# A change to a kernel

A Trainium2 kernel in Tile. Each change is traced through the code before it is run; then its result is given, and at the end why.

## The inputs

From the reference program:

~~~python
D_MODEL = 1024
BATCH = 1
SEQ = 512
DEPTH = 2
DEC_BATCH = 8
DEC_SEQ = 16
PAST_LEN = 256
CHUNK = 64
Q_BLOCK = 128
N_MEM = 256
EPS = 1e-6
FOX_HEADS = 16
FOX_HEAD_DIM = D_MODEL // FOX_HEADS
FOX_WIDTH = FOX_HEADS * FOX_HEAD_DIM
FOX_IN = 3 * FOX_WIDTH + FOX_HEADS + FOX_WIDTH
FOX_SCALE = FOX_HEAD_DIM ** -0.5
MLA_HEADS = 16
MLA_NOPE = 64
MLA_ROPE = 32
MLA_V = 64
MLA_Q_LORA = 384
MLA_KV_LORA = 256
MLA_DOWN = MLA_Q_LORA + MLA_KV_LORA + MLA_ROPE
MLA_SCALE = (MLA_NOPE + MLA_ROPE) ** -0.5
ROPE_THETA = 10000.0
X_HEADS = 4
X_HEAD_DIM = D_MODEL // X_HEADS
X_WIDTH = X_HEADS * X_HEAD_DIM
X_SCALE = X_HEAD_DIM ** -0.5
D_FF = ((8 * D_MODEL + 3 * 256 - 1) // (3 * 256)) * 256
N_FOX = (DEPTH + 1) // 2
N_MLA = DEPTH // 2
kernel_name = "fox_mla_streaming_encoder_step"
_drawn_inputs = setup_inputs
def setup_inputs(seed: int = 0) -> dict:
    key = jax.random.key(seed)
    ks = iter(jax.random.split(key, 40))
    f32 = jnp.float32
    def nrm(shape, scale=1.0):
        return jax.random.normal(next(ks), shape, f32) * scale
    def gain(shape):
        return 1.0 + 0.05 * nrm(shape)
    d = D_MODEL
    return {
        "x_prompt": nrm((BATCH, SEQ, d)),
        "x_sample": nrm((DEC_BATCH, DEC_SEQ, d)),
        "mem_prompt": nrm((BATCH, N_MEM, d)),
        "cache_fox_k": nrm((N_FOX, DEC_BATCH, PAST_LEN, FOX_HEADS, FOX_HEAD_DIM)),
        "cache_fox_v": nrm((N_FOX, DEC_BATCH, PAST_LEN, FOX_HEADS, FOX_HEAD_DIM)),
        "cache_fox_logf": jax.nn.log_sigmoid(3.0 + 0.5 * nrm((N_FOX, DEC_BATCH, PAST_LEN, FOX_HEADS))),
        "cache_mla_ckv": nrm((N_MLA, DEC_BATCH, PAST_LEN, MLA_KV_LORA)),
        "cache_mla_krope": nrm((N_MLA, DEC_BATCH, PAST_LEN, MLA_ROPE)),
        "cache_mem_k": nrm((DEPTH, DEC_BATCH, N_MEM, X_HEADS, X_HEAD_DIM)),
        "cache_mem_v": nrm((DEPTH, DEC_BATCH, N_MEM, X_HEADS, X_HEAD_DIM)),
        "g_mix": gain((DEPTH, d)),
        "g_cross": gain((DEPTH, d)),
        "g_mem": gain((DEPTH, d)),
        "g_ffn": gain((DEPTH, d)),
        "g_final": gain((d,)),
        "w_fox_in": nrm((N_FOX, d, FOX_IN), d ** -0.5),
        "b_fox_f": 3.0 + 0.5 * nrm((N_FOX, FOX_HEADS)),
        "w_fox_out": nrm((N_FOX, FOX_WIDTH, d), FOX_WIDTH ** -0.5),
        "w_mla_a": nrm((N_MLA, d, MLA_DOWN), d ** -0.5),
        "g_mla_q": gain((N_MLA, MLA_Q_LORA)),
        "g_mla_kv": gain((N_MLA, MLA_KV_LORA)),
        "w_mla_qb": nrm((N_MLA, MLA_Q_LORA, MLA_HEADS * (MLA_NOPE + MLA_ROPE)), MLA_Q_LORA ** -0.5),
        "w_mla_kvb": nrm((N_MLA, MLA_KV_LORA, MLA_HEADS * (MLA_NOPE + MLA_V)), MLA_KV_LORA ** -0.5),
        "w_mla_out": nrm((N_MLA, MLA_HEADS * MLA_V, d), (MLA_HEADS * MLA_V) ** -0.5),
        "w_x_q": nrm((DEPTH, d, X_WIDTH), d ** -0.5),
        "w_x_kv": nrm((DEPTH, d, 2 * X_WIDTH), d ** -0.5),
        "w_x_o": nrm((DEPTH, X_WIDTH, d), X_WIDTH ** -0.5),
        "w_ffn_gu": nrm((DEPTH, d, 2 * D_FF), d ** -0.5),
        "w_ffn_down": nrm((DEPTH, D_FF, d), D_FF ** -0.5),
    }
def setup_inputs(seed=0):
    import zlib
    import numpy as np
    out = dict(_drawn_inputs(seed))
    spreads = {}
    factors = {'cache_fox_logf': 6.866, 'g_cross': 7.211, 'g_mla_q': 8.0}
    for name, (base, spread) in spreads.items():
        noise = np.random.default_rng([zlib.crc32(name.encode()), seed]).standard_normal(out[name].shape)
        drawn = base * np.exp(spread * noise) if base else spread * noise
        out[name] = __import__('jax').numpy.asarray(drawn.astype(out[name].dtype))
    for name, factor in factors.items():
        out[name] = (out[name] * factor).astype(out[name].dtype)
    return out
~~~

## The kernel

This version passes the check below. Parts that the changes do not touch are left out, as marked.

~~~python
from contextlib import ExitStack
import numpy as np
import concourse.bass as bass
import concourse.tile as tile
from concourse import mybir
from concourse._compat import with_exitstack
F32 = mybir.dt.float32
F32R = mybir.dt.float32r
BF16 = mybir.dt.bfloat16
AF = mybir.ActivationFunctionType
ALU = mybir.AluOpType
AX = mybir.AxisListType
PSUM = bass.MemoryType.PSUM
DRAM = bass.MemoryType.DRAM
P = 128
D = 1024
KD = D // P
NP = 512
NT = 640
TT = NT // P
HALF = NT // 2
B = 8
TS = 16
PAST = 256
# ... lines 25 to 28 left out
ROPE = 32
QKD = NOPE + ROPE
QL = 384
KVL = 256
DOWN = QL + KVL + ROPE
NMEM = 256
XD = 256
# ... lines 36 to 42 left out
C_ID = 0
C_TRI = 128
# ... lines 45 to 61 left out
    half = ROPE // 2
# ... lines 63 to 71 left out
def fox_mla_kernel(ctx: ExitStack, tc: tile.TileContext, I, O):
    nc = tc.nc
    V, A, G, S, T = nc.vector, nc.scalar, nc.gpsimd, nc.sync, nc.tensor
# ... lines 75 to 79 left out
    drp = ctx.enter_context(tc.tile_pool(name="drp", bufs=1, space=DRAM))
# ... lines 81 to 84 left out
    ident = cst[:, C_ID:C_TRI]
# ... lines 86 to 112 left out
    def psum_t():
        return pat.tile([P, 512], F32, tag="t", name="ps_t", bufs=2)
# ... lines 115 to 121 left out
        for c0, c1, src in srcs:
# ... lines 123 to 128 left out
    class Weight:
# ... lines 130 to 132 left out
        def get(self, which, k):
            for n, hi, lo in self.parts:
                if k < n:
                    return (lo if which else hi)[:, k, :]
                k -= n
    def load_w(cols, k0=0, kt=KD, per=4):
        parts = []
        n = max(c1 for _, c1, _ in cols)
        k = 0
        while k < kt:
            m = min(per, kt - k)
            srcs = []
            for c0, c1, src in cols:
                sv = src[(k0 + k) * P:(k0 + k + m) * P, :].rearrange("(k p) n -> p k n", p=P)
                srcs.append((c0, c1, sv))
            hi, lo = split_unit(srcs, m, n)
            parts.append((m, hi, lo))
            k += m
        return Weight(parts)
    PASSES = ((0, 0), (0, 1), (1, 0))
    def ws_ops(w, wc, acts, ac, kt):
        return [(w.get(wi, k)[:, wc], acts[ai][:, k, ac]) for wi, ai in PASSES for k in range(kt)]
    def as_ops(acts, ac, w, wc, kt):
        ops, k0 = [], 0
# ... lines 157 to 160 left out
    def gemm(ops, n, done, parts=1):
        st = {}
        def step(i):
            def run():
                if i == 0:
                    st["ps"], st["ops"] = psum_mm(), ops()
                m = len(st["ops"])
                for j in range(m * i // parts, m * (i + 1) // parts):
                    l, r = st["ops"][j]
                    T.matmul(st["ps"][:, 0:n], lhsT=l, rhs=r, start=(j == 0), stop=(j == m - 1))
                if i == parts - 1:
                    done(st["ps"])
            return run
        return [step(i) for i in range(parts)]
# ... lines 175 to 181 left out
    def evac_split(hi, lo, ps, scale=None):
        if scale is None:
            A.copy(hi, ps)
            V.tensor_tensor(lo, ps, hi.bitcast(F32), ALU.subtract)
        else:
            A.activation(hi, ps, AF.Copy, scale=scale)
            V.scalar_tensor_tensor(lo, ps, scale, hi.bitcast(F32), ALU.mult, ALU.subtract)
    def sumsq(h, x_ap, n):
        ss = small.tile([P, 1], F32, tag="ss", name="ss")
        A.activation(h, x_ap, AF.Square, scale=float(np.float32(n ** -0.5)), accum_out=ss)
# ... lines 192 to 236 left out
    def out_norm(out_tile, g_row, cls=None):
        nx = (cls or Norm)(g_row)
        if cls is not None:
            for t in range(TT):
                out_tile(t)
                if t:
                    nx.n2(t - 1)
                    nx.xt(t - 1)
                nx.n1(t)
            for half in range(2):
                nx.n2(TT - 1, slice(half * 512, (half + 1) * 512))
                nx.xt(TT - 1, slice(half * 512, (half + 1) * 512))
            return None
        for t in range(TT):
            out_tile(t)
            if t >= 2:
                nx.xt(t - 2)
            if t >= 1:
                nx.n2(t - 1)
            nx.n1(t)
        def rest():
            nx.xt(TT - 2)
            nx.n2(TT - 1)
        return nx, [rest, lambda: nx.xt(TT - 1)]
# ... lines 261 to 263 left out
    def out_tile(acts, w, t, kt, cols=None):
        ac = slice(t * P, (t + 1) * P) if cols is None else cols
        L = []
        for half in range(2):
            L += gemm(lambda half=half: as_ops(acts(), ac, w(), slice(half * 512, (half + 1) * 512), kt),
# ... lines 269 to 274 left out
    kvd = [drp.tile([2, NMEM, D], F32, name=f"kvd{l}") for l in range(2)]
    def mem_list(l, pool):
        w_kv = I["w_x_kv"][l]
        mem = I["mem_prompt"][0].rearrange("(t p) d -> t p d", p=P)
# ... lines 279 to 281 left out
        def gains():
            d["gb"] = npool.tile([P, D], F32, tag="gb", name="gb", bufs=1)
            S.dma_start(d["gb"], I["g_mem"][l].partition_broadcast(P))
            d["mT"] = [hpool.tile([P, KD, NMEM], F32R, tag=f"hT{i}{l}", name=f"mT{i}", bufs=1) for i in range(2)]
        def norm(t):
# ... lines 287 to 290 left out
            to_T(h, d["mT"], t * P, KD)
        groups = [[gains, lambda: norm(0), lambda: norm(1)]]
        for h in range(4):
            for i in range(2):
                c0 = i * D + h * XD
                u = {}
                def load(u=u, c0=c0):
                    u["w"] = load_w([(0, XD, w_kv[:, c0:c0 + XD])])
                    u["row"] = pool().tile([P, 2, XD], F32, tag="mrow", name="mrow", bufs=2)
                def store(u=u, i=i, h=h):
                    S.dma_start(outs[i][:, :, h * XD:(h + 1) * XD], u["row"])
                    S.dma_start(kvd[l][i].rearrange("(t p) n -> p t n", p=P)[:, :, h * XD:(h + 1) * XD], u["row"])
                L = [load]
                for t in range(2):
                    L += gemm(lambda u=u, t=t: as_ops(d["mT"], slice(t * P, (t + 1) * P), u["w"], slice(0, XD), KD),
                              XD, lambda ps, u=u, t=t: A.copy(u["row"][:, t, :], ps[:, 0:XD]), parts=2)
                groups.append(L + [store])
        return groups
# ... lines 309 to 315 stand in the diff
        kso = O["fox_k_s"][0].rearrange("b t h d -> (b t) (h d)")
        vso = O["fox_v_s"][0].rearrange("b t h d -> (b t) (h d)")
        with ExitStack() as st:
            fp = st.enter_context(tc.tile_pool(name="fox", bufs=2, reuse_waits="tile"))
            bfb = fp.tile([P, NH], F32, name="bfb", bufs=1)
            z = fp.tile([P, TT, NH], F32, name="z", bufs=1)
            cq = fp.tile([P, TT - 1, NH], F32, name="cq", bufs=1)
            ckd = drp.tile([NH, NP], F32, name="ckd")
            csd = drp.tile([P, KS], F32, name="csd")
            lfd = drp.tile([P, NH], F32, name="lfd")
            Qbd = [fp.tile([P, B, 32], F32, name=f"Qbd{i}", bufs=1) for i in range(2)]
            def pw_tile():
                return fp.tile([P, NP], F32, tag="pw", name="pw", bufs=4)
            def pt_tile():
                return fp.tile([P, NP], F32, tag="PT", name="PT", bufs=3)
            def logf_list():
# ... lines 332 to 349 left out
                def cum():
                    lf = d["lf"]
                    pc = psum_t()
# ... lines 353 to 357 left out
                    pt = psum_t()
                    for t in range(TT - 1):
                        T.transpose(out=pt[0:NH, t * P:(t + 1) * P], in_=cq[:, t, :], identity=ident)
                    ckT = pt_tile()
                    A.copy(ckT[0:NH], pt[0:NH, :])
                    S.dma_start(ckd, ckT[0:NH])
                def past():
# ... lines 365 to 367 left out
                    ps = psum_t()
                    for tt in range(3):
                        r = P if tt < 2 else TS
                        if tt < 2:
                            cl = buf[:, (1 + tt) * P:(2 + tt) * P].rearrange("p (b h) -> p b h", h=NH)
                            S.dma_start(cl, I["cache_fox_logf"][0, :, tt * P:(tt + 1) * P, :].rearrange("b t h -> t b h"))
                        else:
                            cl = nl
                        ct = fp.tile([P, P], F32, tag="osb", name="osb", bufs=1)
                        V.tensor_copy(ct[0:r].rearrange("p (c b h) -> p c b h", b=B, h=2),
                                      cl.rearrange("p b (c h) -> p c b h", h=2))
                        T.transpose(out=ps[:, tt * P:tt * P + r], in_=ct[0:r], identity=ident[0:r, 0:r])
# ... lines 380 to 383 left out
            vs, ks, qs_, sg, oTs = {}, {}, {}, {}, {}
            load_x(0)
            S.dma_start(cst, I["consts"])
            nx = Norm(I["g_mix"][0])
            def v_list(g):
                c0 = 256 * g
                vn = 272 if g == 0 else 256
                d = {}
                def load():
                    vcols = [(0, 256, w_in[:, 2048 + c0:2048 + c0 + 256])]
                    if g == 0:
                        vcols.append((256, 272, w_in[:, 3072:3088]))
                    d["w"] = load_w(vcols, per=3 if g == 0 else 4)
                    vs[g] = fp.tile([P, TT, 256], F32, tag="vsb", name="vsb")
                def done(ps, t):
                    if g == 0:
                        V.tensor_tensor(z[:, t, :], ps[:, 256:272], bfb, ALU.add)
                    A.copy(vs[g][:, t, :], ps[:, 0:256])
# ... lines 402 to 410 left out
            def k_list(g):
                c0 = 256 * g
                d = {}
                def load():
                    d["w"] = load_w([(0, 256, w_in[:, 1024 + c0:1024 + c0 + 256])])
                    d["row"] = fp.tile([P, TT, 256], F32, tag="krow", name="krow", bufs=1)
# ... lines 417 to 419 left out
                def tr(j):
                    cs_ = slice(j * P, (j + 1) * P)
                    kT = [fp.tile([P, NP], F32R, tag=f"kT{i}", name=f"kT{i}", bufs=3) for i in range(2)]
# ... lines 423 to 436 left out
            def q_list(pr):
                c0 = P * pr
                Q = Qbd[pr % 2]
                d = {}
                def load_q():
                    d["q"] = load_w([(0, P, w_in[:, c0:c0 + P])], per=8)
                    qT = [fp.tile([P, NP], F32R, tag=f"qT{i}", name=f"qT{i}", bufs=2) for i in range(2)]
                    qs_[pr] = (qT, Q)
                def load_g():
                    d["g"] = load_w([(0, P, w_in[:, 3088 + c0:3088 + c0 + P])], per=8)
                    sg[pr] = fp.tile([P, NT], F32, tag="sig", name="sig", bufs=2)
                def done_q(ps, half):
                    qT = qs_[pr][0]
                    n = HALF if half == 0 else NP - HALF
                    evac_split(qT[0][:, half * HALF:half * HALF + n], qT[1][:, half * HALF:half * HALF + n],
                               ps[:, 0:n], FOX_SCALE)
                    if half == 1:
                        for hh in range(2):
                            A.activation(Q[64 * hh:64 * hh + 64, :, TS * hh:TS * hh + TS],
                                         ps[64 * hh:64 * hh + 64, n:HALF].rearrange("p (b t) -> p b t", t=TS),
                                         AF.Copy, scale=FOX_SCALE)
                def done_g(ps, half):
                    A.activation(sg[pr][:, half * HALF:(half + 1) * HALF], ps[:, 0:HALF], AF.Exp, scale=-1.0)
                def sig():
                    A.activation(sg[pr], sg[pr], AF.Ln, bias=1.0)
                    A.activation(sg[pr], sg[pr], AF.Exp, scale=-1.0)
                L = []
                for ld, nm, dn in ((load_q, "q", done_q), (load_g, "g", done_g)):
                    L.append(ld)
                    for half in range(2):
                        L += gemm(lambda nm=nm, half=half: ws_ops(d[nm], slice(0, P), nx.T,
                                                                  slice(half * HALF, (half + 1) * HALF), KD),
                                  HALF, lambda ps, dn=dn, half=half: dn(ps, half), parts=3)
                return L + [sig]
            def prompt_list(pr):
                g, j = divmod(pr, 2)
                d = {}
                def load():
                    d["ck"] = []
                    for hh in range(2):
                        cb = fp.tile([P, NP], F32, tag="ckb", name="ckb", bufs=4)
                        S.dma_start(cb, ckd[2 * pr + hh].partition_broadcast(P))
                        d["ck"].append(cb)
                def scores(qt):
                    n = P * (qt + 1)
                    qs = slice(qt * P, (qt + 1) * P)
                    kT, qT = ks[pr][0], qs_[pr][0]
                    d["pw"] = []
                    for hh in range(2):
# ... lines 486 to 488 left out
                        G.tensor_scalar(pw[:, 0:n], d["ck"][hh][:, 0:n], -1.0, cq[:, qt, h:h + 1], ALU.mult, ALU.add)
# ... lines 490 to 492 left out
                        mm3(sp[:, 0:n], [q[rs, qs] for q in qT], [k[rs, 0:n] for k in kT])
# ... lines 494 to 499 left out
                        d["pw"].append(pw)
                def trans(qt):
                    n = P * (qt + 1)
                    d["PT"] = []
                    for hh in range(2):
                        pt = psum_t()
                        for kt in range(qt + 1):
                            T.transpose(out=pt[:, kt * P:(kt + 1) * P], in_=d["pw"][hh][:, kt * P:(kt + 1) * P],
                                        identity=ident)
# ... lines 509 to 511 left out
                        else:
                            A.copy(PTt[:, 0:n], pt[:, 0:n])
                        d["PT"].append(PTt)
                def values(qt):
                    qs = slice(qt * P, (qt + 1) * P)
                    op = psum_o()
                    for kt in range(qt + 1):
                        for hh in range(2):
                            T.matmul(op[64 * hh:64 * hh + 64, 0:P],
                                     lhsT=vs[g][:, kt, j * P + 64 * hh:j * P + 64 * hh + 64],
                                     rhs=d["PT"][hh][:, kt * P:(kt + 1) * P], start=(kt == 0), stop=(kt == qt))
                    V.tensor_tensor(sg[pr][:, qs], op[:, 0:P], sg[pr][:, qs], ALU.mult)
                L = [load]
                for qt in reversed(range(TT - 1)):
                    L += [lambda qt=qt: scores(qt), lambda qt=qt: trans(qt), lambda qt=qt: values(qt)]
                return L
            def sample_list(pr):
                g, j = divmod(pr, 2)
# ... lines 530 to 552 stand in the diff
                    r0 = 16 * pr + 8 * bq
                    S.dma_start(pw[:, 0:KS], csd[r0:r0 + 8].unsqueeze(1).broadcast_to([8, TS, KS]))
                    jk = small.tile([P, TS], F32, tag="jk", name="jk")
                    cqs = small.tile([P, 1], F32, tag="cqs", name="cqs")
                    V.tensor_tensor_reduce(out=jk, in0=pw[:, PAST:KS], in1=eye16, scale=1.0, scalar=0.0,
                                           op0=ALU.mult, op1=ALU.add, accum_out=cqs)
                    G.tensor_scalar(pw[:, 0:KS], pw[:, 0:KS], -1.0, cqs, ALU.mult, ALU.add)
                    G.tensor_tensor(pw[:, PAST:KS], pw[:, PAST:KS], cm16, ALU.add)
                    sp = psum_s()
                    for b in range(4):
                        T.matmul(sp[32 * b:32 * b + 32, 0:KS], lhsT=Q[:, 4 * bq + b, :], rhs=d["KT"][:, b, :],
# ... lines 564 to 570 left out
                    bm = cst[:, C_BM + P * bq:C_BM + P * (bq + 1)]
                    V.tensor_tensor(pw[:, 272:400].rearrange("p (b t) -> p b t", t=TS),
                                    pw[:, PAST:KS].unsqueeze(1).broadcast_to([P, B, TS]),
                                    bm.rearrange("p (b t) -> p b t", t=TS), ALU.mult)
                def trans():
                    pt = psum_t()
                    for i, o in enumerate((0, P, 272)):
                        T.transpose(out=pt[:, i * P:(i + 1) * P], in_=d["pw"][:, o:o + P], identity=ident)
                    d["PT"] = pt_tile()
                    A.copy(d["PT"][:, 0:3 * P], pt[:, 0:3 * P])
                def values():
                    op = psum_o()
                    for kt in range(3):
                        for b in range(4):
                            rhs = d["vr"][:, 2 * b + kt, :] if kt < 2 else vs[g][:, TT - 1, cs_]
                            T.matmul(op[32 * b:32 * b + 32, 0:P], lhsT=d["PT"][:, kt * P + 32 * b:kt * P + 32 * b + 32],
                                     rhs=rhs, start=(kt == 0), stop=(kt == 2), tile_position=(0, 32 * b))
                    d["osb"] = fp.tile([P, P], F32, tag="osb", name="osb", bufs=1)
                    A.copy(d["osb"], op[:, 0:P])
                def turn(bq):
                    pt = psum_t()
                    T.transpose(out=pt[:, 0:P], in_=d["osb"], identity=ident)
                    s0 = NP + 64 * bq
# ... lines 594 to 599 left out
                for bq in range(2):
                    L += [lambda bq=bq: load(bq), lambda: keys(0), lambda: keys(1), lambda bq=bq: scores(bq),
                          trans, values, lambda bq=bq: turn(bq)]
                return L
            def finish(pr):
                if pr < 7:
                    oT = [fp.tile([P, 1, NT], F32R, tag=f"oT{i}", name=f"oT{i}", bufs=1) for i in range(2)]
                else:
                    both = fp.tile([P, 2, 1, NT], F32R, tag="vsb", name="oT7")
                    oT = [both[:, i] for i in range(2)]
                A.copy(oT[0][:, 0, :], sg[pr])
                G.tensor_tensor(oT[1][:, 0, :], sg[pr], oT[0][:, 0, :].bitcast(F32), ALU.subtract)
                oTs[pr] = oT
            def out_list(pr):
                d = {}
                def load():
                    d["w"] = load_w([(0, 1024, w_out)], k0=pr, kt=1, per=1)
                return load, [out_tile(lambda: oTs[pr], lambda: d["w"], t, 1) for t in range(TT)]
# ... lines 618 to 621 left out
            S.dma_start(bfb, I["b_fox_f"][0].partition_broadcast(P))
            for q in Qbd:
                G.memset(q, 0.0)
            nx.all(0)
            for t in range(TT):
                if t + 1 < TT:
                    nx.all(t + 1)
                vl[1 + t]()
            vl[-1]()
            merge(logf_list(), k_list(0) + q_list(0))
            mems = mem_list(0, lambda: fp) + mem_list(1, lambda: fp)
            for pr in range(8):
# ... lines 634 to 636 left out
                elif pr < 7:
                    fill += q_list(pr + 1)
# ... lines 639 to 641 left out
                if pr % 2 == 1 and pr < 7:
                    fill += q_list(pr + 1)
# ... lines 644 to 653 left out
            w = load_w([(0, 1024, w_out)], k0=6, kt=2, per=1)
            def last(t):
                ac = slice(t * P, (t + 1) * P)
                for half in range(2):
                    for f in gemm(lambda half=half: [(oTs[6 + i][ai][:, 0, ac], w.get(wi, i)[:, half * 512:(half + 1) * 512])
                                                     for i in range(2) for wi, ai in PASSES],
                                  512, lambda ps, half=half: add_x(t, half, ps)):
                        f()
# ... lines 662 to 668 stand in the diff
            for q in Qps:
                G.memset(q, 0.0)
            qs_, oTp, oTs = {}, {}, {}
            def q_list(h):
# ... lines 673 to 683 stand in the diff
                    hs = slice(half * HALF, half * HALF + n)
                    evac_split(qT[0][:, dt, hs], qT[1][:, dt, hs], ps[:, 0:n], X_SCALE)
                    if half == 1:
                        o = TS * (h % 2)
                        A.activation(Q[:, 2 * (h % 2) + dt, :, o:o + TS],
# ... lines 689 to 700 stand in the diff
                ss = small.tile([P, 1], F32, tag="ssum", name="ssum")
                A.activation(pw, sp[:, 0:NMEM], AF.Exp, bias=nm, accum_out=ss)
                softmax_tail(pw, ss, NMEM)
# ... lines 704 to 724 stand in the diff
                    d["pw"] = [buf[:, j * NMEM:(j + 1) * NMEM] for j in range(2)]
                    for j in range(2):
                        qc = slice((2 * q2 + j) * P, (2 * q2 + j + 1) * P)
                        sp = psum_s()
                        for dt in range(2):
                            mm3(sp[:, 0:NMEM], [q[:, dt, qc] for q in qs_[h]], [k[:, dt, :] for k in d["kT"]],
                                start=(dt == 0), stop=(dt == 1))
                        softmax(d["pw"][j], sp)
                def trans():
                    d["PT"] = [xp.tile([P, 2, 256], F32R, tag=f"PT{i}", name=f"PT{i}", bufs=1) for i in range(2)]
                    pt = psum_t()
                    for mt in range(2):
                        for j in range(2):
                            i = 2 * mt + j
                            T.transpose(out=pt[:, i * P:(i + 1) * P], in_=d["pw"][j][:, mt * P:(mt + 1) * P],
                                        identity=ident)
                    evac_split(d["PT"][0], d["PT"][1], pt.rearrange("p (m q) -> p m q", q=256))
                def values(q2):
                    op = psum_o()
                    for dt in range(2):
                        for mt in range(2):
                            mm3(op[:, dt * 256:(dt + 1) * 256], [v[:, mt, dt * P:(dt + 1) * P] for v in d["v"]],
                                [p_[:, mt, :] for p_ in d["PT"]], start=(mt == 0), stop=(mt == 1))
                    oc = slice(q2 * 256, (q2 + 1) * 256)
                    evac_split(oTp[h][0][:, :, oc], oTp[h][1][:, :, oc], op.rearrange("p (d q) -> p d q", q=256))
                L = [load, keys]
                for q2 in range(2):
                    L += [lambda q2=q2: scores(q2), trans, lambda q2=q2: values(q2)]
                return L
            def sample_list(pr, bq):
# ... lines 755 to 775 stand in the diff
                    for dt in range(2):
                        for b in range(4):
                            T.matmul(d["sp"][32 * b:32 * b + 32, 0:NMEM], lhsT=Q[:, 2 * hh + dt, 4 * bq + b, :],
                                     rhs=d["KT"][b // 2][:, b % 2, dt, :], start=(hh == 0 and dt == 0),
                                     stop=(hh == 1 and dt == 1), tile_position=(0, 32 * b))
                    if hh == 1:
                        d["pw"] = xp.tile([P, NMEM], F32, tag="pws", name="pws", bufs=2)
                        softmax(d["pw"], d["sp"])
                def trans():
                    pt = psum_t()
                    for mt in range(2):
                        T.transpose(out=pt[:, mt * P:(mt + 1) * P], in_=d["pw"][:, mt * P:(mt + 1) * P], identity=ident)
                    d["PT"] = xp.tile([P, 256], F32, tag="PTs", name="PTs", bufs=1)
                    A.copy(d["PT"], pt[:, 0:256])
                def values(hh):
                    if hh == 0:
                        d["op"] = psum_o()
                    hc = slice((2 * pr + hh) * XD, (2 * pr + hh + 1) * XD)
                    vr = []
                    for b2 in range(2):
                        v = xp.tile([P, 4, XD], F32, tag="vr", name="vr", bufs=2)
                        S.dma_start(v, mv[:, 8 * bq + 4 * b2:8 * bq + 4 * b2 + 4, hc])
                        vr.append(v)
                    for mt in range(2):
                        for b in range(4):
                            T.matmul(d["op"][32 * b:32 * b + 32, hh * XD:(hh + 1) * XD],
                                     lhsT=d["PT"][:, mt * P + 32 * b:mt * P + 32 * b + 32],
# ... lines 803 to 809 stand in the diff
                    for i in range(4):
                        T.transpose(out=pt[:, i * P:(i + 1) * P], in_=d["osb"][:, i * P:(i + 1) * P], identity=ident)
                    for hh in range(2):
                        if (pr, hh) not in oTs:
                            oTs[pr, hh] = [xp.tile([P, 2, P], F32R, name=f"oTs{pr}{hh}{i}", bufs=1) for i in range(2)]
                        src = pt[:, hh * 256:(hh + 1) * 256].rearrange("p (d b h q) -> p d b h q", d=2, h=2, q=TS)
                        dst = [o[:, :, 64 * bq:64 * bq + 64].rearrange("p d (b q) -> p d b q", q=TS) for o in oTs[pr, hh]]
                        evac_split(dst[0], dst[1], src[:, :, :, hh, :])
# ... lines 818 to 821 left out
            def out_list(h):
                d = {}
                def load():
                    d["w"] = load_w([(0, 1024, w_o)], k0=2 * h, kt=2, per=1)
                tiles = [out_tile(lambda: oTp[h], lambda: d["w"], t, 2) for t in range(TT - 1)]
                tiles.append(out_tile(lambda: oTs[h // 2, h % 2], lambda: d["w"], TT - 1, 2, cols=slice(0, P)))
                return load, tiles
            def out_steps(h):
# ... lines 830 to 836 stand in the diff
            merge(sample_list(1, 0), prompt_list(2), out_steps(0))
            merge(sample_list(1, 1), prompt_list(3), out_steps(1))
            for f in out_steps(2):
                f()
            ld, tiles = out_list(3)
            ld()
            return out_norm(lambda t: [f() for f in tiles[t]], I["g_ffn"][l])
    def ffn_phase(l, nx, rest, g_next, cls=None):
        w_gu, w_dn = I["w_ffn_gu"][l], I["w_ffn_down"][l]
        NG = DFF // P // 2
        KH = KD // 2
        W = KH * P
        H0, H1 = slice(0, HALF), slice(HALF, NT)
        with tc.tile_pool(name=f"ffn{l}", bufs=2, reuse_waits="tile") as fp:
            avs, aTs, acts = {}, {}, {}
            def quarter(r, c):
                return [nx.T[i].tiles[c][:, :, r] for i in range(2)]
            def sums():
                big = [fp.tile([P, 2, KH, HALF], F32, tag="big", name="big", bufs=2) for _ in range(2)]
# ... lines 856 to 861 left out
                def split(n, src, eng):
                    acts[n] = [fp.tile([P, KH, HALF], F32R, name=f"{n}{i}", bufs=1) for i in range(2)]
                    A.copy(acts[n][0], src)
                    eng.tensor_tensor(acts[n][1], src, acts[n][0].bitcast(F32), ALU.subtract)
                def tmp():
                    return fp.tile([P, KH, HALF], F32, tag="a", name="stmp", bufs=2)
# ... lines 868 to 877 left out
            def alloc(g):
                t = fp.tile([P, 2, 2, NT], F32R, tag="big", name="aT", bufs=2)
                aTs[g] = [t[:, 0], t[:, 1]]
            def a_tile():
                return fp.tile([P, 2, NT], F32, tag="a", name="a", bufs=2)
            def finish(g, j, r):
                a, (hi, lo) = avs[g], aTs[g]
                A.copy(hi[:, j, r], a[:, j, r])
                V.tensor_tensor(lo[:, j, r], a[:, j, r], hi[:, j, r].bitcast(F32), ALU.subtract)
            def plain(g):
                a = avs[g] = a_tile()
                L = []
                for n in range(2):
                    d = {}
                    def load(j, n=n, d=d):
                        f0 = n * DFF + (g + NG * j) * P
                        d[j] = load_w([(0, P, w_gu[:, f0:f0 + P])], per=8)
                    def done(ps, j, hs, n=n):
                        if n == 0:
                            A.activation(a[:, j, hs], ps[:, 0:HALF], AF.Silu)
                        else:
                            V.tensor_tensor(a[:, j, hs], ps[:, 0:HALF], a[:, j, hs], ALU.mult)
                            finish(g, j, hs)
                    for hs in (H0, H1):
                        for j in range(2):
                            if hs is H0:
                                L.append(lambda load=load, j=j: load(j))
                            L += gemm(lambda d=d, j=j, hs=hs: ws_ops(d[j], slice(0, P), nx.T, hs, KD), HALF,
                                      lambda ps, j=j, hs=hs, done=done: done(ps, j, hs))
# ... lines 907 to 937 left out
            def winograd(c0, out):
                d = {}
                def tmp(nm, bufs=1):
                    return fp.tile([P, HALF], F32, tag=nm, name=nm, bufs=bufs)
                def product(w, x, done):
                    def ops():
                        return [(d[w][wi][:, k, :], acts[x][ai][:, k, :]) for wi, ai in PASSES for k in range(KH)]
# ... lines 945 to 975 left out
            def down(gs):
                d = {}
                def load(half, g):
                    raw = wpool.tile([P, UNIT], F32, tag="raw", name="raw", bufs=2)
                    rv = raw.rearrange("p (j n) -> p j n", j=2)
                    S.dma_start(rv, w_dn.rearrange("(j g p) n -> g p j n", j=2, p=P)[g][:, :, half * 512:(half + 1) * 512])
                    d[half, g] = split_pair((raw, 2 * W))
                def tile_half(t, half):
                    ac = slice(t * P, (t + 1) * P)
                    def ops():
                        return [(aTs[g][ai][:, j, ac], d[half, g][j][wi]) for g in gs for j in range(2) for wi, ai in PASSES]
# ... lines 987 to 994 left out
            for g in range(1, NG):
                gate, up = gate_up(g)
                run(gate)
                if g % 2 == 0:
                    load, tile_half = down([g - 2, g - 1])
# ... lines 1000 to 1005 left out
            load, tile_half = down([NG - 1])
# ... lines 1007 to 1010 left out
    def mla_phase(nx, rest):
# ... lines 1012 to 1014 left out
        NA = DOWN // 2
# ... lines 1016 to 1020 left out
        with ExitStack() as st:
            mp = st.enter_context(tc.tile_pool(name="mla", bufs=1, reuse_waits="tile"))
# ... lines 1023 to 1052 left out
            def down_b(ps, t):
# ... lines 1054 to 1056 left out
                kv = ps[:, QL - NA:QL - NA + KVL]
                kr = ps[:, QL - NA + KVL:NA]
                ck = cks if t == TT - 1 else mp.tile([P, KVL], F32, tag="CT", name="ckr", bufs=2)
# ... lines 1060 to 1071 left out
            def turn(t):
                to_T(crow(t), cqT, t * P, 3)
                ck = cks_[t]
# ... lines 1075 to 1107 left out
            for i, t in enumerate(order):
                def done(ps):
                    cks_[t] = down_b(ps, t)
# ... lines 1111 to 1131 left out
            def kv_weight(g):
# ... lines 1133 to 1137 left out
                src = raw.rearrange("p (k h s e) -> p k s h e", k=2, h=4, s=2)
# ... lines 1139 to 1144 left out
            def rows_list(g):
                d = {}
                def load():
                    d["w"] = q_weight(g)
                    rows[g] = qrow_tile()
                    if g == 0:
                        qsr[0] = qs_tile()
# ... lines 1152 to 1159 left out
            def values_list(g):
                def load():
                    wkv[g] = kv_weight(g)
                    vrows[g] = mp.tile([P, TT - 1, 256], F32, tag="vsb", name="vsb", bufs=2)
# ... lines 1164 to 1238 left out
            def sample_list(b):
                d = {}
                cr = CR[b % 2]
                def load():
                    S.dma_start(cr, I["cache_mla_ckv"][0, b].rearrange("(t p) c -> p t c", p=P))
                    d["kr"] = mp.tile([P, 2, ROPE], F32, tag="krc", name="krc", bufs=2)
                    S.dma_start(d["kr"], I["cache_mla_krope"][0, b].rearrange("(t p) c -> p t c", p=P))
                def keys():
                    CT = d["CT"] = mp.tile([P, 2, KS], F32, tag="CT", name="CT", bufs=2)
                    KR = d["KR"] = mp.tile([ROPE, KS], F32, tag="KR", name="KR", bufs=2)
                    pt = psum_t()
                    for c in range(2):
                        for t in range(2):
                            T.transpose(out=pt[:, c * 256 + t * P:c * 256 + (t + 1) * P], in_=cr[:, t, c * P:(c + 1) * P],
                                        identity=ident)
# ... lines 1254 to 1260 left out
                def scores(hf):
                    hs = slice(8 * hf, 8 * hf + 8)
# ... lines 1263 to 1282 left out
                def values(hf):
                    hs = slice(8 * hf, 8 * hf + 8)
# ... lines 1285 to 1309 left out
            def prompt_list(pr):
# ... lines 1311 to 1341 left out
                def values(qt):
                    op = psum_o()
                    for kt in range(qt + 1):
                        for hh in range(2):
                            c0 = 64 * (2 * j + hh)
# ... lines 1347 to 1361 left out
            def out_list(g):
                d = {}
                def load():
                    d["w"] = load_w([(0, 1024, w_out)], k0=2 * g, kt=2, per=1)
                tiles = [out_tile(lambda: oTp[g], lambda: d["w"], t, 2) for t in range(TT - 1)]
                tiles.append(out_tile(lambda: [o[:, 2 * g:2 * g + 2, :] for o in oTs], lambda: d["w"], TT - 1, 2, cols=slice(0, P)))
                return load, tiles
# ... lines 1369 to 1393 left out
            return out_norm(lambda t: [f() for f in tiles[t]], I["g_cross"][1])
# ... lines 1395 to 1406 left out
    nr = ffn_phase(0, *nr, I["g_mix"][1])
    nr = mla_phase(*nr)
    nr = cross_phase(1, *nr)
    ffn_phase(1, *nr, I["g_final"], cls=Last)
_IN = {
    "x_prompt": (1, 512, 1024), "x_sample": (8, 16, 1024), "mem_prompt": (1, 256, 1024),
    "cache_fox_k": (1, 8, 256, 16, 64), "cache_fox_v": (1, 8, 256, 16, 64), "cache_fox_logf": (1, 8, 256, 16),
    "cache_mla_ckv": (1, 8, 256, 256), "cache_mla_krope": (1, 8, 256, 32),
    "cache_mem_k": (2, 8, 256, 4, 256), "cache_mem_v": (2, 8, 256, 4, 256),
# ... lines 1416 to 1423 left out
    "y_prompt": (1, 512, 1024), "y_sample": (8, 16, 1024),
    "fox_k_p": (1, 1, 512, 16, 64), "fox_v_p": (1, 1, 512, 16, 64), "fox_logf_p": (1, 1, 512, 16),
    "mla_ckv_p": (1, 1, 512, 256), "mla_krope_p": (1, 1, 512, 32),
    "mem_k_p": (2, 1, 256, 4, 256), "mem_v_p": (2, 1, 256, 4, 256),
    "fox_k_s": (1, 8, 16, 16, 64), "fox_v_s": (1, 8, 16, 16, 64), "fox_logf_s": (1, 8, 16, 16),
    "mla_ckv_s": (1, 8, 16, 256), "mla_krope_s": (1, 8, 16, 32),
}
# ... lines 1431 to 1437 stand in the diff
    O = {n: nc.dram_tensor("out_" + n, s, F32, kind="ExternalOutput").ap() for n, s in _OUT.items()}
    with tile.TileContext(nc) as tc:
        fox_mla_kernel(tc, I, O)
    r = run_bass_kernel_spmd(nc, [arrays], core_ids=[0])
    return tuple(r.results[0]["out_" + n] for n in _OUT)
~~~

## The check

Each version is built for the chip and then run in the instruction-level simulator with its race detector on. The run must end, and the outputs must be finite and agree with the reference within bounds. A version can fail by a data race, a semaphore race, a deadlock, NaN or inf, wrong values, a read of memory that it has not written, or a refusal by the build. The simulator fills memory that was never written with NaN and refuses most reads of bytes that still belong to an earlier tile. Tile gives a tile its slot at its first write; tiles of one tag take their slots in the order in which the code first writes them, while other ready work may be reordered; a deadlock over slots is found when the kernel is built.

## Change 1, to the kernel above

~~~diff
--- before.py
+++ after.py
@@ -309,7 +309,7 @@
     def fox_phase():
         w_in = I["w_fox_in"][0]
         w_out = I["w_fox_out"][0]
-        ck = I["cache_fox_k"][0].rearrange("b (tt t) h d -> t (b tt) (h d)", t=P)
+        ck = I["cache_fox_k"][0].rearrange("b (m j) h d -> j (b m) (h d)", j=32)
         cv = I["cache_fox_v"][0].rearrange("b (tt t) h d -> t (b tt) (h d)", t=P)
         ko = O["fox_k_p"][0, 0].rearrange("(t p) h d -> p t (h d)", p=P)
         vo = O["fox_v_p"][0, 0].rearrange("(t p) h d -> p t (h d)", p=P)
@@ -530,23 +530,18 @@
                 cs_ = slice(j * P, (j + 1) * P)
                 d = {}
                 def load(bq):
-                    d["kr"] = fp.tile([P, 8, P], F32, tag="kr", name="kr", bufs=1)
-                    S.dma_start(d["kr"], ck[:, 8 * bq:8 * bq + 8, pr * P:(pr + 1) * P])
+                    d["kr"] = fp.tile([P, 32, 32], F32, tag="kr", name="kr", bufs=2)
+                    for i in range(4):
+                        c0 = pr * P + 32 * i
+                        S.dma_start(d["kr"][32 * i:32 * i + 32], ck[:, 32 * bq:32 * bq + 32, c0:c0 + 32])
                     d["vr"] = fp.tile([P, 8, P], F32, tag="vr", name="vr", bufs=2)
                     S.dma_start(d["vr"], cv[:, 8 * bq:8 * bq + 8, pr * P:(pr + 1) * P])
                     d["KT"] = fp.tile([P, 4, KS], F32, tag="KT", name="KT", bufs=2)
                     V.tensor_copy(d["KT"][:, :, PAST:KS],
                                   ks[pr][1][:, bq * 64:(bq + 1) * 64].rearrange("p (b t) -> p b t", t=TS))
                 def keys(b2):
-                    pt = psum_t()
-                    for i in range(4):
-                        T.transpose(out=pt[:, i * P:(i + 1) * P], in_=d["kr"][:, 4 * b2 + i, :], identity=ident)
-                    src = pt[:, :].rearrange("p (b t) -> p b t", t=PAST)
-                    dst = d["KT"][:, 2 * b2:2 * b2 + 2, 0:PAST]
-                    if b2 == 0:
-                        V.tensor_copy(dst, src)
-                    else:
-                        A.copy(dst, src)
+                    V.transpose(d["KT"][:, 2 * b2:2 * b2 + 2, 0:PAST],
+                                d["kr"][:, 16 * b2:16 * b2 + 16, :].rearrange("p (b m) i -> p b (m i)", b=2))
                 def scores(bq):
                     Q = qs_[pr][1]
                     pw = d["pw"] = pw_tile()
@@ -662,7 +657,7 @@
             return out_norm(last, I["g_cross"][0])
     def cross_phase(l, nx, rest):
         w_q, w_o = I["w_x_q"][l], I["w_x_o"][l]
-        mk = I["cache_mem_k"][l].rearrange("b (m p) h d -> p (b m) (h d)", p=P)
+        mk = I["cache_mem_k"][l].rearrange("b (m j) h d -> b j m (h d)", j=32)
         mv = I["cache_mem_v"][l].rearrange("b (m p) h d -> p (b m) (h d)", p=P)
         with tc.tile_pool(name=f"x{l}", bufs=2, reuse_waits="tile") as xp:
             Qps = [xp.tile([P, 4, B, 32], F32, name=f"Qp{i}", bufs=1) for i in range(2)]
@@ -673,11 +668,13 @@
                 Q = Qps[h // 2]
                 L = []
                 d = {}
-                def load(dt):
-                    if dt == 0:
-                        qs_[h] = [xp.tile([P, 2, NP], F32R, tag=f"qT{i}", name=f"qT{i}", bufs=2) for i in range(2)]
-                    c0 = h * XD + dt * P
-                    d[dt] = load_w([(0, P, w_q[:, c0:c0 + P])], per=8)
+                def load():
+                    qs_[h] = [xp.tile([P, 2, NP], F32R, tag=f"qT{i}", name=f"qT{i}", bufs=2) for i in range(2)]
+                    d["w"] = load_w([(0, XD, w_q[:, h * XD:(h + 1) * XD])])
+                def ops(dt, half):
+                    hs = slice(half * HALF, (half + 1) * HALF)
+                    return [(d["w"].get(wi, k).rearrange("p (n t) -> p t n", t=2)[:, dt], nx.T[ai][:, k, hs])
+                            for wi, ai in PASSES for k in range(KD)]
                 def done(ps, dt, half):
                     qT = qs_[h]
                     n = HALF if half == 0 else NP - HALF
@@ -689,12 +686,17 @@
                                      ps[:, n:HALF].rearrange("p (b t) -> p b t", t=TS), AF.Copy, scale=X_SCALE)
                 for half in range(2):
                     for dt in range(2):
-                        if half == 0:
-                            L.append(lambda dt=dt: load(dt))
-                        L += gemm(lambda dt=dt, half=half: ws_ops(d[dt], slice(0, P), nx.T,
-                                                                  slice(half * HALF, (half + 1) * HALF), KD),
-                                  HALF, lambda ps, dt=dt, half=half: done(ps, dt, half), parts=3)
-                return L
+                        L += gemm(lambda dt=dt, half=half: ops(dt, half), HALF,
+                                  lambda ps, dt=dt, half=half: done(ps, dt, half), parts=3)
+                return [load] + L
+            def load_keys(src, h):
+                r = xp.tile([P, 8, 64], F32, tag="kr", name="kr", bufs=6)
+                for g in range(4):
+                    c0 = h * XD + 64 * g
+                    S.dma_start(r[32 * g:32 * g + 32], src[:, :, c0:c0 + 64])
+                return r
+            def turn_keys(dst, r):
+                V.transpose(dst, r.rearrange("p m (i t) -> p t m i", t=2))
             def softmax(pw, sp):
                 nm = small.tile([P, 1], F32, tag="nm", name="nm")
                 V.tensor_reduce(out=nm, in_=sp[:, 0:NMEM], axis=AX.X, op=ALU.max, negate=True)
@@ -704,21 +706,16 @@
             def prompt_list(h):
                 d = {}
                 def load():
-                    d["kv"] = []
-                    for i in range(2):
-                        r = xp.tile([P, 2, XD], F32, tag="kr", name="kr", bufs=4)
-                        S.dma_start(r, kvd[l][i].rearrange("(t p) n -> p t n", p=P)[:, :, h * XD:(h + 1) * XD])
-                        d["kv"].append(r)
+                    d["k"] = load_keys(kvd[l][0].rearrange("(m j) n -> j m n", j=32), h)
+                    d["vr"] = xp.tile([P, 2, XD], F32, tag="kr", name="vp", bufs=6)
+                    S.dma_start(d["vr"], kvd[l][1].rearrange("(t p) n -> p t n", p=P)[:, :, h * XD:(h + 1) * XD])
                 def keys():
                     d["kT"] = [xp.tile([P, 2, NMEM], F32R, tag=f"kT{i}", name=f"kT{i}", bufs=1) for i in range(2)]
-                    pt = psum_t()
-                    for dt in range(2):
-                        for mt in range(2):
-                            T.transpose(out=pt[:, dt * NMEM + mt * P:dt * NMEM + (mt + 1) * P],
-                                        in_=d["kv"][0][:, mt, dt * P:(dt + 1) * P], identity=ident)
-                    evac_split(d["kT"][0], d["kT"][1], pt.rearrange("p (d m) -> p d m", m=NMEM))
+                    kt = xp.tile([P, 2, NMEM], F32, tag="kr", name="ktp", bufs=6)
+                    turn_keys(kt, d["k"])
+                    evac_split(d["kT"][0], d["kT"][1], kt)
                     d["v"] = [xp.tile([P, 2, XD], F32R, tag=f"v{i}", name=f"v{i}", bufs=1) for i in range(2)]
-                    evac_split(d["v"][0], d["v"][1], d["kv"][1])
+                    evac_split(d["v"][0], d["v"][1], d["vr"])
                     oTp[h] = [xp.tile([P, 2, NP], F32R, tag=f"oT{i}", name=f"oT{i}", bufs=3) for i in range(2)]
                 def scores(q2):
                     buf = npool.tile([P, D], F32, tag="hn", name="hn", bufs=2)
@@ -755,21 +752,9 @@
                 Q = Qps[pr]
                 d = {"KT": {}}
                 def keys(hh, b):
-                    hc = slice((2 * pr + hh) * XD, (2 * pr + hh + 1) * XD)
                     if b % 2 == 0:
                         d["KT"][b // 2] = xp.tile([P, 2, 2, NMEM], F32, tag="KT", name="KT", bufs=2)
-                    kr = xp.tile([P, 2, XD], F32, tag="kr", name="kr", bufs=4)
-                    S.dma_start(kr, mk[:, 2 * (4 * bq + b):2 * (4 * bq + b) + 2, hc])
-                    pt = psum_t()
-                    for dt in range(2):
-                        for mt in range(2):
-                            T.transpose(out=pt[:, dt * NMEM + mt * P:dt * NMEM + (mt + 1) * P],
-                                        in_=kr[:, mt, dt * P:(dt + 1) * P], identity=ident)
-                    src = pt.rearrange("p (d m) -> p d m", m=NMEM)
-                    if b % 2 == 0:
-                        V.tensor_copy(d["KT"][b // 2][:, 0], src)
-                    else:
-                        A.copy(d["KT"][b // 2][:, 1], src)
+                    turn_keys(d["KT"][b // 2][:, b % 2], load_keys(mk[4 * bq + b], 2 * pr + hh))
                 def scores(hh):
                     if hh == 0:
                         d["sp"] = psum_s()
@@ -803,7 +788,7 @@
                                      rhs=vr[b // 2][:, 2 * (b % 2) + mt, :],
                                      start=(mt == 0), stop=(mt == 1), tile_position=(0, 32 * b))
                     if hh == 1:
-                        d["osb"] = xp.tile([P, 512], F32, tag="kr", name="osb", bufs=4)
+                        d["osb"] = xp.tile([P, 512], F32, tag="kr", name="osb", bufs=6)
                         A.copy(d["osb"], d["op"])
                 def turn():
                     pt = psum_t()
@@ -830,7 +815,7 @@
                 ld, tiles = out_list(h)
                 return [ld] + sum(tiles, [])
             ql = q_list(0)
-            for f in ql[:6] + rest[:1] + ql[6:8] + rest[1:] + ql[8:] + q_list(1):
+            for f in ql[:5] + rest[:1] + ql[5:7] + rest[1:] + ql[7:] + q_list(1):
                 f()
             merge(sample_list(0, 0), prompt_list(0), q_list(2))
             merge(sample_list(0, 1), prompt_list(1), q_list(3))
@@ -1431,7 +1416,7 @@
 def kernel(**inputs):
     import concourse.bacc as bacc
     from concourse.bass_utils import run_bass_kernel_spmd
-    nc = bacc.Bacc("TRN2", target_bir_lowering=False, num_devices=1)
+    nc = bacc.Bacc("TRN2", target_bir_lowering=False, num_devices=1, dynamic_dma_scratch_size=1024)
     arrays = {name: np.ascontiguousarray(inputs[name]) for name in _IN}
     arrays["consts"] = const_table()
     I = {n: nc.dram_tensor(n, a.shape, F32, kind="ExternalInput").ap() for n, a in arrays.items()}
~~~

### Trace

1. The hunks, in order.
 - The `ck` view becomes `j (b m) (h d)` with j=32.
 - Fox `load`: `kr` becomes [128,32,32], bufs 1 to 2, filled by four 32-partition DMAs.
 - Fox `keys`: four PE transposes through `psum_t` and a copy become one `V.transpose` into `KT`.
 - The `mk` view becomes `b j m (h d)`.
 - Cross `q_list`: one 256-column weight, with operands taken at column step 2. The list shrinks.
 - New `load_keys` and `turn_keys`; tag `kr` goes to bufs=6.
 - `prompt_list` and the sample `keys` use them; `osb` follows to bufs=6.
 - The `ql` slices shift by one.
 - `dynamic_dma_scratch_size=1024`.

2. Fox view and load. `cache_fox_k[0]` is [8,256,16,64]. With j=32, m=8, so `ck` is [32, 64, 1024]. The b stride is 256·1024 elements and m's is 32·1024; 8 of the latter make the former, so (b m) merges. For bq=0 the slice is 0:32 (batches 0 to 3, eight m each); for bq=1 it is 32:64. Destination `d["kr"][32*i:32*i+32]` is [32,32,32], as is the source. At pr=7, i=3, c0 = 896+96 = 992 and it ends at 1024. The four DMAs fill partitions 0:32, 32:64, 64:96 and 96:128, so all of `kr` is written before `keys`. Bounds hold.

3. Fox keys. Does a 32×32-block transpose give the full transpose wanted? The Trainium skill's VectorE page says DVE transposes 32×32 blocks independently, not a 128×128. Before it, kr[32i+j, 8b+m, c] = K[b, 32m+j, 128pr+32i+c]. Each (i, b, m) block has j on partitions and c along the row; transposed in place of position, KT[32i+c, b, 32m+j] receives that value. The partition is then channel 32i+c and the column is position 32m+j, which is what the old PE path produced. For b2=1, slots 16:32 are batches 2 and 3 and go to `KT[:, 2:4, 0:PAST]`. Both operands are [128,2,256], and 256 is a multiple of 32, so no block crosses a batch boundary. The data are fp32 in SBUF on both sides and both start at partition 0. The block mapping closes the question.

4. `KT` columns 256:272 still come from `V.tensor_copy(d["KT"][:, :, PAST:KS]`, disjoint from the transposed columns. Each `scores` matmul reads all 272 columns, so every byte has a writer. The removed block takes with it the PE-to-evacuation waits; now DMA to VectorE to PE remains, three accesses to Tile tiles whose dependencies Tile tracks.

5. Slots of fox `kr`. Trip bq=0 takes one slot, bq=1 the other, the next pr the first again. A reuse waits only on both `keys` calls of a load earlier in the code. No later instruction is needed, so no cycle appears here.

6. Cross weight. `load_w([(0, XD, ...)])` with per=4 makes two parts of 4×256 = 1024 elements per partition; the old code made two of 8×128 = 1024. `mem_list` already forms the 4×256 shape. `get(wi,k)` for k=0..3 uses part 0 and for k=4..7 part 1. The result is [128,256]; `rearrange("p (n t) -> p t n", t=2)[:, dt]` is [128,128] with step 2. For dt=1 the last element is 1+2·127 = 255, in bounds. The moving operand is unchanged at 320 columns. TensorE's strided stationary read stays along the free dimension, with one partition dimension.

7. Is the query's channel order matched by every key reader? Row n of dt now holds channel 2n+dt. `load_keys` gives r[32g+j, m, c] = K[32m+j, 256h+64g+c]. `turn_keys` views c as 2i+t, and after block transposition out[32g+i, t, 32m+j] = K[32m+j, 256h+64g+2i+t]. Since 64g+2i+t = 2(32g+i)+t, partition p and slot t hold channel 2p+t. That equals the query order. Prompt scores pair `q[:, dt, qc]` with `k[:, dt, :]`; sample scores pair `Q[:, 2 * hh + dt, ...]` with `KT[b // 2][:, b % 2, dt, :]`. The dot product is permuted equally on both sides. V and the output projection keep their order.

8. Is the `V.transpose` in `turn_keys` acceptable as an operand? Its input is [128,2,8,32] with steps t=1, m=64, i=2, while its outputs are [128,2,256]. The counts are 512 each and the innermost input run is exactly one 32-wide block. m and i even merge, because 32·2=64. Whether the builder compares the two free shapes literally is not shown, and the Trainium skill does not say. Size, dtype and partition starts are legal; a residual build risk remains.

9. Sources. `mk[4*bq+b]` is [32,8,1024]; the last index is b=7, head 3, c0=768+192=960, ending at 1024. `kvd[l][0]` is [256,1024], viewed (m j) as [32,8,1024]. It is written by `store` through a Tile DRAM tile, and the read is of that same tile, so the overlap is tracked as RAW. The four DMAs cover r wholly; `vr` reads `kvd[l][1]` in the old order.

10. Tag `kr` with 6 slots of 2 KiB: [8,64], [2,256] and 512 floats are all 2048 bytes. Possibly live together are prompt `k`, `vr`, `ktp`, sample `kr` tiles and `osb`. `osb` is freed by `turn`, `k` by `turn_keys`, `vr` and `ktp` by `evac_split`. `ktp` is first written while `k` and `vr` are held, leaving three more slots, and the sample tiles free themselves by the transpose next to their load. No tile needs a later-written tile of the tag to be released.

11. `evac_split(d["kT"][0], d["kT"][1], kt)` now reads SBUF. `A.copy` then `V.tensor_tensor` have [128,2,256] shapes throughout, both SBUF inputs at partition 0, so the different-quadrant hang clause does not apply.

12. List slices. The new list is load plus four gemms of three steps, 13 entries. `ql[:5]` is load, all of dt=0, and one step of dt=1; `ql[5:7]` ends dt=1 of half 0; `ql[7:]` starts half 1. Half 0 reads columns 0:320, tiles 0 to 2, which `out_norm` has already turned with xt(0..2). Half 1 needs tiles 3 and 4, issued by `rest[:1]` and `rest[1:]` before it. The points equal the old ones.

13. Space. Fox grows by 4 KiB and cross by 4 KiB per partition, in pools that are scoped apart. The Trainium skill's SBUF page counts a 16 KiB carveout for SWDGE descriptor rings; at 1024 bytes about 15 KiB return. Every printed DMA is issued by `S`, which is HWDGE and does not use those rings. Left-out lines cannot be checked for a GpSimd DMA.

14. Weighing: no ordering, slot or indexing fault followed. The riskiest access is the stepped 4-D read in `turn_keys`; 64g+2i+t = 2(32g+i)+t closes its values, leaving only a shape refusal by the builder as a doubt. The forecast is a pass.

Verdict before the run: it passes the check (chance of passing: 76 in 100).

### Result

The version passed the check. It also gave the right result on a Trainium2 chip.

## Why change 1 passed

A near version read memory that it had not written, or went out of bounds:

~~~text
RuntimeError: Attempt to read data for sbuf tensor hT00_6693 (id: 891) accessed memory that's potentially conflicting with
  - mT0_4953 (line 285, id: 645)
~~~

From that version to this one:

~~~diff
--- before.py
+++ after.py
@@ -816,5 +816,5 @@
                 return [ld] + sum(tiles, [])
             ql = q_list(0)
-            for f in ql[:6] + rest[:1] + ql[6:8] + rest[1:] + ql[8:] + q_list(1):
+            for f in ql[:5] + rest[:1] + ql[5:7] + rest[1:] + ql[7:] + q_list(1):
                 f()
             merge(sample_list(0, 0), prompt_list(0), q_list(2))
~~~

The change could most easily have broken at the hand-counted slices of `ql`. `q_list` now returns `[load] + L`: one load and four `gemm` lists of three steps, 13 entries instead of 14. Half 0 is entries 0 to 6.

The line `ql[:5] + rest[:1] + ql[5:7] + rest[1:] + ql[7:]` therefore finishes half 0 before `rest[1:]`, and starts half 1 after it. Half 1 reads columns 320:640, and 512:640 are written only by `nx.xt(TT - 1)`, the last entry of `rest`.

The near version kept `ql[:6]` and `ql[6:8]`. There `ql[6:8]` is the last step of half 0 and the first step of half 1, issued ahead of `rest[1:]`. That step's matmuls read columns 512:640 before this phase wrote them. The message fits: `mT0` is made under `tag=f"hT{i}{l}"`, so `hT00` likely occupies the slot that `mT0` used, and the unwritten bytes still belonged to it.

The rule comes from the check and the message: a read issued before its tile has written those bytes finds memory that was never written or, as here, an earlier tile's data. Tile orders a read only after writes that the code has already issued.

The trace in hindsight. The forecast was right, and step 12 decided it with a correct count of entries and slices. One statement there is short: "Half 1 needs tiles 3 and 4". Columns 320:640 touch tiles 2, 3 and 4, since tile 2 is 256:384; `nx.xt(t - 2)` has already turned tile 2, so the conclusion stands. The run settles step 8's doubt about the builder accepting the 4-D input against the 3-D output, and the block mapping of steps 3 and 7. Step 13's "about 15 KiB return" rested on a guess about the unit and per-partition effect of the scratch setting, and on left-out lines for GpSimd DMAs; the pass shows only that the space sufficed. Step 10's "No tile needs a later-written tile of the tag to be released" is false for the prompt's `k`: `turn_keys(kt, d["k"])` releases it by writing `ktp`, a later tile of the same tag `kr`; what avoids a deadlock there is a free slot among the six while `k` and `vr` are held, as the same step counts.

To carry over. When a change alters how many steps a list holds, recount every hand-written slice that interleaves it with producers, and check that no step reading a column range is issued before the step that writes it.
